# A change to a kernel

A Trainium2 kernel in Tile. Each change is traced through the code before it is run; then its result is given, and at the end why.

## The inputs

From the reference program:

~~~python
D_MODEL = 1024
BATCH = 1
SEQ = 1024
DEPTH = 1
DEC_BATCH = 1
DEC_SEQ = 64
PAST_LEN = 128
CHUNK = 64
PLE_DIM = 256
W_A = D_MODEL
N_BLOCKS_A = 16
BLOCK_A = W_A // N_BLOCKS_A
CONV_W = 4
LRU_C = 8.0
N_HEADS_B = 16
HEAD_DIM = 64
W_B = N_HEADS_B * HEAD_DIM
Q_BLOCK = 128
N_BRANCH = 2
D_IN_TOTAL = 2 * W_A + 4 * W_B + N_HEADS_B + N_BRANCH * D_MODEL
EPS = 1e-6
kernel_name = "hawk_fox_parallel_stream_step"
_drawn_inputs = setup_inputs
def setup_inputs(seed: int = 0) -> dict:
    key = jax.random.key(seed)
    ks = jax.random.split(key, 32)
    f32 = jnp.float32
    nrm = lambda k, shape, s=1.0: (jax.random.normal(k, shape, f32) * s)
    u_a = jax.random.uniform(ks[20], (DEPTH, W_A), f32, minval=0.9, maxval=0.999)
    a0 = u_a ** (1.0 / LRU_C)
    return {
        "x_prompt": nrm(ks[0], (BATCH, SEQ, D_MODEL)),
        "x_sample": nrm(ks[1], (DEC_BATCH, DEC_SEQ, D_MODEL)),
        "p_prompt": nrm(ks[2], (DEPTH, BATCH, SEQ, PLE_DIM)),
        "p_sample": nrm(ks[3], (DEPTH, DEC_BATCH, DEC_SEQ, PLE_DIM)),
        "cache_k": nrm(ks[4], (DEPTH, DEC_BATCH, PAST_LEN, N_HEADS_B, HEAD_DIM)),
        "cache_v": nrm(ks[5], (DEPTH, DEC_BATCH, PAST_LEN, N_HEADS_B, HEAD_DIM)),
        "cache_logf": jax.nn.log_sigmoid(3.0 + nrm(ks[6], (DEPTH, DEC_BATCH, PAST_LEN, N_HEADS_B))),
        "state_h": nrm(ks[7], (DEPTH, DEC_BATCH, W_A), 0.5),
        "state_conv": nrm(ks[8], (DEPTH, DEC_BATCH, CONV_W - 1, W_A)),
        "w_in": nrm(ks[9], (DEPTH, D_MODEL, D_IN_TOTAL), D_MODEL ** -0.5),
        "conv_w": nrm(ks[10], (DEPTH, CONV_W, W_A), 0.5),
        "conv_b": nrm(ks[11], (DEPTH, W_A), 0.01),
        "w_rg_a": nrm(ks[12], (DEPTH, N_BLOCKS_A, BLOCK_A, BLOCK_A), BLOCK_A ** -0.5),
        "b_rg_a": nrm(ks[13], (DEPTH, W_A), 0.01),
        "w_rg_x": nrm(ks[14], (DEPTH, N_BLOCKS_A, BLOCK_A, BLOCK_A), BLOCK_A ** -0.5),
        "b_rg_x": nrm(ks[15], (DEPTH, W_A), 0.01),
        "a_param": jnp.log(a0) - jnp.log1p(-a0),
        "b_f": 3.0 + nrm(ks[16], (DEPTH, N_HEADS_B), 0.5),
        "w_branch": nrm(ks[17], (DEPTH, N_BRANCH, W_A, D_MODEL), W_A ** -0.5),
        "w_o": nrm(ks[18], (DEPTH, D_MODEL, D_MODEL), D_MODEL ** -0.5),
        "g_pre": 1.0 + nrm(ks[19], (DEPTH, D_MODEL), 0.01),
        "g_post": 1.0 + nrm(ks[21], (DEPTH, D_MODEL), 0.01),
        "w_ple_gate": nrm(ks[22], (DEPTH, D_MODEL, D_MODEL), D_MODEL ** -0.5),
        "w_ple_proj": nrm(ks[23], (DEPTH, PLE_DIM, D_MODEL), PLE_DIM ** -0.5),
        "g_ple": 1.0 + nrm(ks[24], (DEPTH, D_MODEL), 0.01),
    }
def setup_inputs(seed=0):
    import zlib
    import numpy as np
    out = dict(_drawn_inputs(seed))
    spreads = {}
    factors = {'cache_logf': 14.419,
     'b_rg_a': 46.096,
     'b_rg_x': 42.548,
     'g_pre': 5.664,
     'g_post': 42.057,
     'g_ple': 64.0,
     'state_conv': 2.946,
     'conv_b': 5.969}
    for name, (base, spread) in spreads.items():
        noise = np.random.default_rng([zlib.crc32(name.encode()), seed]).standard_normal(out[name].shape)
        drawn = base * np.exp(spread * noise) if base else spread * noise
        out[name] = __import__('jax').numpy.asarray(drawn.astype(out[name].dtype))
    for name, factor in factors.items():
        out[name] = (out[name] * factor).astype(out[name].dtype)
    return out
~~~

## The kernel

This version passes the check below. Parts that the changes do not touch are left out, as marked.

~~~python
from collections import deque
import concourse.bass as bass
import concourse.tile as tile
from concourse import mybir
F32 = mybir.dt.float32
F32R = mybir.dt.float32r
AF = mybir.ActivationFunctionType
ALU = mybir.AluOpType
AX = mybir.AxisListType
P = 128
D = 1024
KT = D // P
SEQ = 1024
DEC = 64
T = SEQ + DEC
NBLK = SEQ // P
PAST = 128
NH = 16
HD = 64
NP = NH // 2
PLE = 256
EPS = 1e-6
NEG = -1e30
C_XA, C_GA, C_Q, C_K, C_V, C_GB, C_FL, C_MA, C_MB = (
    0, 1024, 2048, 3072, 4096, 5120, 6144, 6160, 7184)
CH = [(0, 364), (364, 364), (728, 360)]
VCH = [(0, 346), (346, 346), (692, 348)]
W_SC = 1092
GC = 364
LAT_S0, LAT_S1, LAT_T, LAT_V = 2500.0, 3200.0, 2500.0, 1500.0
AHEAD = 4000
GA_EARLY = (1, 3, 5)
LN1P = [1.0 / 15, 1.0 / 13, 1.0 / 11, 1.0 / 9, 1.0 / 7, 1.0 / 5, 1.0 / 3]
class Pool:
    def __init__(self, tc, **kw):
        self.guard = tc.tile_pool(**kw)
        self.pool = self.guard.__enter__()
    def tile(self, *a, **kw):
        return self.pool.tile(*a, **kw)
    def close(self):
        self.guard.__exit__(None, None, None)
def hybrid_step(tc, a, o):
    nc = tc.nc
    PSUM = bass.MemoryType.PSUM
    act, dve, pool, pe, sp = nc.scalar, nc.vector, nc.gpsimd, nc.tensor, nc.sync
    def sb(name, bufs=1, side=None):
        kw = {"side": side} if side else {}
        return Pool(tc, name=name, bufs=bufs, reuse_waits="tile", **kw)
    def ps(name, bufs=1):
        return Pool(tc, name=name, bufs=bufs, space=PSUM, reuse_waits="tile")
    def f(ap):
        return ap.bitcast(F32)
    def copy_act(out, in_, scale=1.0):
        act.activation(out=out, in_=in_, func=AF.Copy, scale=scale)
    def sub(eng, out, in0, in1):
        eng.tensor_tensor(out=out, in0=in0, in1=in1, op=ALU.subtract)
    dram = Pool(tc, name="dram", bufs=1, space=bass.MemoryType.DRAM)
    d_rows = dram.tile([NH, 6, SEQ], F32, name="d_rows")
    d_cs = dram.tile([2, NH, PAST + DEC], F32, name="d_cs")
    d_ma = dram.tile([KT, P, T], F32, name="d_ma")
    d_mb = dram.tile([KT, P, T], F32, name="d_mb")
    d_y = dram.tile([NP, P, T], F32, name="d_y")
    d_gb = dram.tile([KT, P, T], F32, name="d_gb")
    d_ga = dram.tile([KT, P, T], F32, name="d_ga")
    d_mix = dram.tile([KT, P, T], F32, name="d_mix")
    cst = sb("cst")
    warm = cst.tile([P, 1], F32, name="warm")
    dve.memset(warm[:, :], 1.0)
    act.activation(out=warm[:, :], in_=warm[:, :], func=AF.Sqrt)
    ident = cst.tile([P, P], F32, name="ident")
# ... lines 71 to 73 left out
    mask = cst.tile([P, P], F32, name="mask")
# ... lines 75 to 77 left out
    mask_s = cst.tile([P, PAST + DEC], F32, name="mask_s")
# ... lines 79 to 83 left out
    head_of = cst.tile([2, P], F32, name="head_of")
# ... lines 85 to 89 left out
    ones = cst.tile([P, PAST + DEC], F32, name="ones")
    pool.memset(ones[:, :], 1.0)
    vt = cst.tile([P, 96], F32, name="vt")
    sp4 = cst.tile([P, KT], F32, name="sp4")
    nsp8 = cst.tile([P, KT], F32, name="nsp8")
    fin = cst.tile([P, 8, KT], F32, name="fin")
    fl = cst.tile([P, NBLK + 1, NH], F32, name="fl")
    lp = cst.tile([P, NH], F32, name="lp")
    small = sb("small", bufs=4)
    def tiny(n, name, w=1, tag=None):
        return small.tile([P, w], F32, name=name, tag=tag or name)[:n, :]
    def rstd_of(ss, out, scale, tmp=None):
        n = ss.shape[0]
        v, y, t = tmp or [tiny(n, f"r_{c}") for c in "vyt"]
        dve.tensor_scalar(out=v, in0=ss, scalar1=scale, scalar2=EPS, op0=ALU.mult, op1=ALU.add)
        act.activation(out=y, in_=v, func=AF.Sqrt)
        dve.reciprocal(out=y, in_=y)
        dve.tensor_tensor(out=t, in0=y, in1=y, op=ALU.mult)
        dve.tensor_tensor(out=t, in0=t, in1=v, op=ALU.mult)
        dve.tensor_scalar(out=t, in0=t, scalar1=-0.5, scalar2=1.5, op0=ALU.mult, op1=ALU.add)
        dve.tensor_tensor(out=out, in0=y, in1=t, op=ALU.mult)
    def half_log1p_exp_neg_abs(pl, x, w, name):
        e, s, q = (pl.tile([P, w], F32, name=f"{name}_{k}")[:, :] for k in "esq")
# ... lines 113 to 123 left out
    def three(out, ah, al, bh, bl, start, stop):
        pe.matmul(out, ah, bh, start=start, stop=False)
        pe.matmul(out, ah, bl, start=False, stop=False)
        pe.matmul(out, al, bh, start=False, stop=stop)
    def passes(out, pairs):
        for i, ((ah, al), (bh, bl)) in enumerate(pairs):
            three(out, ah, al, bh, bl, i == 0, i == len(pairs) - 1)
    def passes_half(out, pairs):
        n = len(pairs)
        for i, (xhl, (bh, bl)) in enumerate(pairs):
            if i == 0:
                pe.matmul(out, xhl, bh, start=True, stop=False)
            pe.matmul(out[:DEC, :], xhl[:, :DEC], bl, start=False, stop=False)
            if i > 0:
                pe.matmul(out, xhl, bh, start=False, stop=(i == n - 1))
    def panel_steps(pl, wh, wl, xs, evac, chunks=CH):
        for c, (t0, n) in enumerate(chunks):
            acc = pl.tile([P, 512], F32, name="acc", tag="acc")
            for k in range(KT):
                three(acc[:, :n], wh[:, k, :], wl[:, k, :], xs[k][0][:, t0:t0 + n], xs[k][1][:, t0:t0 + n],
                      k == 0, k == KT - 1)
                if k == KT - 1:
                    evac(c, t0, n, acc[:, :n])
                yield
    def run(steps):
        for _ in steps:
            pass
# ... lines 151 to 168 left out
    def choose():
        if qk_left and may_project[0](qk_left[0]) and len(gates) <= n_gates - 2:
            p = qk_left.popleft()
            ks, qs_ = (w_in[:, c + p * P:c + (p + 1) * P] for c in (C_K, C_Q))
            return [(ks, ("k", p)), (qs_, ("q", p))]
        if gates:
            src, dst = gates.popleft()
            return [(src, ("r", dst))]
        if not qk_left and later:
            return [later.popleft()]
        return []
    def fetch(src, tag):
        raw = wpool.tile([P, KT, P], F32, name="wraw")
        tc.keep_in_program_order(sp.dma_start(raw[:, :, :], src.rearrange("(k p) n -> p k n", p=P)))
        ahead.append([tag, raw, None])
    chosen = deque()
    def look_ahead():
        while len(ahead) < 2:
            if not chosen:
                chosen.extend(choose())
            if not chosen:
                return
            fetch(*chosen.popleft())
    def split_next(eng):
        if ahead and ahead[0][2] is None:
            raw = ahead[0][1]
            wh = wpool.tile([P, KT, P], F32R, name="wh")
            wl = wpool.tile([P, KT, P], F32R, name="wl")
            copy_act(wh[:, :, :], raw[:, :, :])
            sub(eng, wl[:, :, :], raw[:, :, :], f(wh[:, :, :]))
            ahead[0][2] = (wh, wl)
    def panel(eng=None):
        look_ahead()
        if not ahead:
            return None
        split_next(eng or dve)
        tag, _, w = ahead.popleft()
        look_ahead()
        split_next(eng or dve)
        return tag, w
    def spill(dst, t0, n, z):
        s = wpool.tile([P, GC], F32, name="st")
        copy_act(s[:, :n], z)
        act.dma_start(dst[:, t0:t0 + n], s[:, :n])
    mm = ps("mm", bufs=2)
    xpool = sb("xpool")
    XH = [xpool.tile([P, 4, T], F32R, name=f"xh{g}") for g in range(2)]
    XL = [xpool.tile([P, 4, T], F32R, name=f"xl{g}") for g in range(2)]
# ... lines 217 to 220 left out
    g_pre = p1.tile([P, D], F32, name="g_pre")
    bf = p1.tile([P, NH], F32, name="bf")
    x_src = [(a["x_prompt"][b * P:(b + 1) * P, :], P, b * P) for b in range(NBLK)]
    x_src.append((a["x_sample"], DEC, SEQ))
    wvh = p1.tile([P, KT, 1040], F32R, name="wvh")
    wvl = p1.tile([P, KT, 1040], F32R, name="wvl")
    wf_raw = p1.tile([P, KT, NH], F32, name="wf_raw")
    xsl = p1.tile([P, KT, P], F32R, name="xsl")
    x_in = []
    x_nm = {}
    def load_x(b):
        src, n, _ = x_src[b]
        t = p1.tile([P, D], F32, name="x_in", tag="x_in", bufs=2)
        sp.dma_start(t[:n, :], src)
        x_in.append(t)
    def load_wv(k):
        raw = p1.tile([P, D], F32, name="wv_raw", tag="wv_raw", bufs=3)
        sp.dma_start(raw[:, :], w_in[k * P:(k + 1) * P, C_V:C_V + D])
        copy_act(wvh[:, k, :D], raw[:, :])
        sub(dve, wvl[:, k, :D], raw[:, :], f(wvh[:, k, :D]))
    def norm_x(b):
        _, n, t0 = x_src[b]
        x = x_in[b]
        xn = p1.tile([P, D], F32, name="xn", tag="xn", bufs=1)
        ss = tiny(n, "ss")
        act.activation(out=xn[:n, :], in_=x[:n, :], func=AF.Square, accum_out=ss)
        r = tiny(n, "r_r")
        rstd_of(ss, r, 1.0 / D)
        dve.scalar_tensor_tensor(out=xn[:n, :], in0=x[:n, :], scalar=r, in1=g_pre[:n, :],
                                 op0=ALU.mult, op1=ALU.mult)
        x_nm[b] = xn
    def turn_x(b):
        _, n, t0 = x_src[b]
        xn = x_nm.pop(b)
        for g in range(2):
            tp = p1t.tile([P, 4, P], F32, name="tp", tag="tp")
# ... lines 257 to 277 left out
    vec = p1.tile([96, P], F32, name="vec")
# ... lines 279 to 285 left out
    for b in range(NBLK + 1):
        _, n, t0 = x_src[b]
# ... lines 288 to 292 left out
        accs = [p1v.tile([P, 512], F32, name="vacc", tag="vacc") for _ in VCH]
        def weights(k, c):
            c0, w = VCH[c]
            return wvh[:, k, c0:c0 + w], wvl[:, k, c0:c0 + w]
        def evac_v(c):
# ... lines 298 to 300 left out
            v_sb = p1.tile([P, VCH[-1][1]], F32, name="v_sb", tag="v_sb", bufs=2)
            copy_act(v_sb[:n, :wv], acc[:n, :wv])
            if b == NBLK:
                lo = p1.tile([DEC, VCH[-1][1]], F32, name="v_lo", tag="v_lo", bufs=1)
# ... lines 305 to 311 left out
        if b == 0:
# ... lines 313 to 319 left out
            vt_p = p1t.tile([P, 4, P], F32, name="vt_p", tag="tp")
# ... lines 321 to 323 left out
        for c, (_, w) in enumerate(VCH):
# ... lines 325 to 337 left out
    tri = p1b.tile([P, P], F32, name="tri")
# ... lines 339 to 344 left out
    lf = p1b.tile([P, NBLK + 1, NH], F32, name="lf")
# ... lines 346 to 350 left out
    def gate_panel():
        (_, dst), w = panel()
        run(panel_steps(mm, *w, xs, lambda c, t0, n, z: spill(dst, t0, n, z)))
    gate_panel()
    nb = NBLK * NH
    cum_p = p1t.tile([P, 512], F32, name="cum_p", tag="tp")
    pe.matmul(cum_p[:, :nb], tri[:, :], lf2[:, :nb], start=True, stop=True)
    tot_p = p1v.tile([P, 512], F32, name="tot_p", tag="vacc")
    pe.matmul(tot_p[:, :nb], ones[:, :P], lf2[:, :nb], start=True, stop=True)
    cs_p = p1v.tile([P, 512], F32, name="cs_p", tag="vacc")
    pe.matmul(cs_p[:, :NH], tri[:, :], lp[:, :], start=True, stop=True)
    cs_p2 = p1v.tile([P, 512], F32, name="cs_p2", tag="vacc")
    pe.matmul(cs_p2[:DEC, :NH], ones[:, :DEC], lp[:, :], start=True, stop=False)
    pe.matmul(cs_p2[:DEC, :NH], tri[:DEC, :DEC], lf[:DEC, NBLK, :], start=False, stop=True)
    off = p1b.tile([P, NBLK, NH], F32, name="off")
# ... lines 366 to 368 left out
    cum = p1b.tile([P, NBLK, NH], F32, name="cum")
    cum2 = cum.rearrange("p b h -> p (b h)")
    dve.tensor_tensor(out=cum2, in0=cum_p[:, :nb], in1=off.rearrange("p b h -> p (b h)"), op=ALU.add)
    cs = p1b.tile([P, 2, NH], F32, name="cs")
# ... lines 373 to 375 left out
    for half in range(2):
        ct = p1t.tile([P, 512], F32, name="ct", tag="tp")
        for j in range(4):
            pe.transpose(ct[:NH, j * P:(j + 1) * P], cum[:, half * 4 + j, :], ident[:, :])
        cr = p1b.tile([NH, 6, 512], F32R, name="cr", tag="cr", bufs=2)
# ... lines 381 to 387 left out
    cs_t = p1t.tile([P, 512], F32, name="cs_t", tag="tp")
    pe.transpose(cs_t[:NH, :PAST], cs[:, 0, :], ident[:, :])
    pe.transpose(cs_t[:NH, PAST:PAST + DEC], cs[:DEC, 1, :], ident[:DEC, :DEC])
    cs_r = p1b.tile([NH, 2, PAST + DEC], F32, name="cs_r")
# ... lines 392 to 396 left out
    neg = p1b.tile([P, KT], F32, name="neg")
# ... lines 398 to 408 left out
    qs = p2.tile([P, P], F32, name="qs")
    pool.memset(qs[:, :], 0.0)
    diag = [tuple(p2.tile([P, 512], F32R, name=f"diag{i}{s}") for s in "hl") for i in range(2)]
# ... lines 412 to 418 left out
    def spent(ns):
        now[0] += ns
    def project_k(p):
        for j in range(2):
            h = 2 * p + j
            t = {n: p2.tile([P, SEQ], F32R, name=n, tag=n, bufs=3) for n in ("q1", "q2", "k1", "k2")}
# ... lines 425 to 427 left out
        k_t[p] = p2.tile([P, T], F32, name="k_t", tag="k_t", bufs=1)
        def evac(c, t0, n, z):
            m = min(n, SEQ - t0)
            copy_act(k_t[p][:, t0:t0 + n], z)
            for j in range(2):
                t, zj = heads[2 * p + j], z[j * HD:(j + 1) * HD, :m]
                copy_act(t["k1"][:HD, t0:t0 + m], zj)
                sub(dve, t["k2"][:HD, t0:t0 + m], zj, f(t["k1"][:HD, t0:t0 + m]))
            if c == len(CH) - 1:
                for j in range(2):
                    t = heads[2 * p + j]
                    sp.dma_start(f(t["k1"][HD:, :]), f(t["k1"][:HD, :]))
        return evac
    def project_q(p):
        def evac(c, t0, n, z):
            m = min(n, SEQ - t0)
            for j in range(2):
                t, zj = heads[2 * p + j], z[j * HD:(j + 1) * HD, :m]
                copy_act(t["q1"][:HD, t0:t0 + m], zj, HD ** -0.5)
                dve.scalar_tensor_tensor(out=t["q1"][HD:, t0:t0 + m], in0=zj, scalar=HD ** -0.5,
                                         in1=f(t["q1"][:HD, t0:t0 + m]), op0=ALU.mult, op1=ALU.subtract)
            if m < n:
                for j in range(2):
                    js = slice(j * HD, (j + 1) * HD)
                    copy_act(qs[js, js], z[js, m:n], HD ** -0.5)
            if c == len(CH) - 1:
                for j in range(2):
                    t = heads[2 * p + j]
                    sp.dma_start(f(t["q2"][:HD, :]), f(t["q1"][:HD, :]))
                qk_at[p] = now[0] + 5000.0
# ... lines 458 to 478 left out
    def load_v(p):
        raw = p2.tile([P, NBLK, P], F32, name="v_raw", tag="v_raw", bufs=1)
        sp.dma_start(raw[:, :, :], o["v_prompt"][:, p * P:(p + 1) * P].rearrange("(b q) d -> q b d", q=P))
        for j in range(2):
            vv = p2.tile([P, NBLK, 2, HD], F32R, name="vv", tag="vv", bufs=3)
            src = raw[:, :, j * HD:(j + 1) * HD]
            pool.tensor_copy(vv[:, :, 0, :], src)
            sub(pool, vv[:, :, 1, :], src, f(vv[:, :, 0, :]))
            heads_v[2 * p + j] = vv
    heads_v = {}
    smp = {}
    def load_sample(p):
        cols = slice(p * P, (p + 1) * P)
        L = PAST + DEC
        t = {n: p2.tile(s, F32, name=n, tag=n, bufs=1) for n, s in
             (("kc", [P, P]), ("vc", [P, P]), ("vn", [DEC, P]), ("ckr", [2, L]), ("cqr", [1, P]))}
        sp.dma_start(t["kc"][:, :], a["cache_k"][:, cols])
        sp.dma_start(t["vc"][:, :], a["cache_v"][:, cols])
        sp.dma_start(t["vn"][:, :], o["v_sample"][:, cols])
        sp.dma_start(t["ckr"][:, :], d_cs[1, 2 * p:2 * p + 2, :])
        sp.dma_start(t["cqr"].rearrange("o (h t) -> o h t", h=2), d_cs[0:1, 2 * p:2 * p + 2, PAST:])
        smp[p] = t
    def scores(h, q2, par, pr):
# ... lines 502 to 506 left out
        s = p2s.tile([P, 1024 if big else 512], F32, name="s2" if big else "s1", tag="s2" if big else "s1")
# ... lines 508 to 533 left out
    def turn(u, g, q2, pr):
        tp = p2t.tile([P, 512], F32, name="tp2", tag="tp2")
# ... lines 536 to 541 left out
        else:
            th = p2.tile([P, 512], F32R, name="th", tag="th", bufs=2)
            tl = p2.tile([P, 512], F32R, name="tl", tag="tl", bufs=2)
# ... lines 545 to 553 left out
    def values(u, g, h, q2):
        vv = heads_v[h]
        if g == 0:
            pvs[u] = p2v.tile([P, 512], F32, name="pv", tag="pv")
# ... lines 558 to 566 left out
        if g == q2:
            lo = p2.tile([HD, 256], F32, name="lo", tag="lo", bufs=1)
            y = p2.tile([HD, 256], F32, name="y", tag="y", bufs=2)
# ... lines 570 to 573 left out
    def keys_out(p, g):
        bs = range(4 * g, min(4 * g + 4, NBLK + 1))
        tp = p2t.tile([P, 512], F32, name="tpk", tag="tp2")
        st = p2.tile([P, 512], F32, name="k_st", tag="k_st", bufs=1)
# ... lines 578 to 589 left out
    LS = PAST + DEC
    def sample_keys(p):
        t = smp[p]
        t["ks"] = p2.tile([P, LS], F32, name="ks", tag="ks", bufs=1)
        tp = p2t.tile([P, 512], F32, name="tps", tag="tp2")
        pe.transpose(tp[:, :P], t["kc"][:, :], ident[:, :])
        spent(109.0)
        copy_act(t["ks"][:, :PAST], tp[:, :P])
        pool.tensor_copy(t["ks"][:, PAST:], k_t[p][:, SEQ:])
    def sample_scores(p):
        t = smp[p]
        s = p2s.tile([P, 512], F32, name="s1", tag="s1")
# ... lines 602 to 609 left out
        pr = t["pr"] = p2.tile([P, LS], F32, name="prs", tag="prs", bufs=1)
# ... lines 611 to 613 left out
    def sample_turn(p):
        t = smp[p]
        pr = t["pr"]
        tp = p2t.tile([P, 512], F32, name="tps2", tag="tp2")
        pe.transpose(tp[:, :P], pr[:, :PAST], ident[:, :])
        pe.transpose(tp[:DEC, P:2 * P], pr[:, PAST:], ident[:, :])
        spent(218.0)
        pt = t["pt"] = p2.tile([P, 2, P], F32, name="pts", tag="pts", bufs=1)
        copy_act(pt[:, 0, :], tp[:, :P])
        copy_act(pt[:DEC, 1, :], tp[:DEC, P:2 * P])
    def sample_values(p):
        t = smp.pop(p)
        pv = p2v.tile([P, 512], F32, name="pvs", tag="pv")
        pe.matmul(pv[:, :P], t["vc"][:, :], t["pt"][:, 0, :], start=True, stop=False)
        pe.matmul(pv[:, :P], t["vn"][:, :], t["pt"][:DEC, 1, :], start=False, stop=True)
        spent(440.0)
        ys = p2.tile([P, DEC], F32, name="ys", tag="ys", bufs=1)
        for j in range(2):
            js = slice(j * HD, (j + 1) * HD)
            dve.tensor_copy(ys[js, :], pv[js, js])
        sp.dma_start(d_y[p][:, SEQ:], ys[:, :])
    units = [(h, q2) for h in range(NH) for q2 in (0, 3, 1, 2)]
    U = len(units)
    UP = 8
# ... lines 638 to 682 left out
    def go(step):
        kind, x, i = step
        if kind == "s":
            h, q2 = units[x]
            big = q2 >= 2
            if i == 0:
                prs[x] = [p2.tile([P, 1024 if big else 512], F32, name="pb" if big else "pm",
# ... lines 690 to 724 left out
    def buffers_free(p):
        return p == 0 or all(x in done for x in (("s", UP * (p - 1) + 3, 1), ("ss", p - 1, 0), ("ko", p - 1, 2)))
# ... lines 727 to 730 left out
    while s_q or t_q or v_q:
# ... lines 732 to 740 left out
        elif not next(fill, False):
            at, best = min((r, i) for i, r in ((i, ready(q[0])) for i, q in enumerate((s_q, v_q, t_q)) if q)
                           if r is not None)
            now[0] = max(now[0], at)
# ... lines 745 to 748 left out
    p2.close()
    mm.close()
    mm = ps("mm8", bufs=5)
    ypool = sb("ypool", side="right")
    ya = [(ypool.tile([P, T], F32R, name=f"yah{k}"), ypool.tile([P, T], F32R, name=f"yal{k}")) for k in range(KT)]
    p3 = sb("p3")
    us, gws = {}, {}
    def cv(v, k):
        return vt[:, v + k:v + k + 1]
    def recur_in(k):
        raw = p3.tile([P, 2, P], F32, name="g_raw")
        gh = p3.tile([P, 2, P], F32R, name="g_h")
        gl = p3.tile([P, 2, P], F32R, name="g_l")
        pool.memset(raw[:, :, :], 0.0)
        for i, name in enumerate(("w_rg_a", "w_rg_x")):
            for j in range(2):
                js = slice(j * HD, (j + 1) * HD)
                sp.dma_start(raw[js, i, js], a[name][2 * k + j])
        xp = p3.tile([P, W_SC + 3], F32, name="xp")
        pool.memset(xp[:, 0:3], 0.0)
        pool.memset(xp[:, W_SC + 2:W_SC + 3], 0.0)
        hist = vt[:, V_HIST:V_HIST + 24].rearrange("p (j k) -> p j k", k=KT)
        pool.tensor_copy(xp[:, SEQ + 3:SEQ + 6], hist[:, :, k])
        def evac(c, t0, n, z):
            m = min(n, SEQ - t0)
            copy_act(xp[:, t0 + 3:t0 + 3 + m], z[:, :m])
            if m < n:
                copy_act(xp[:, SEQ + 6:SEQ + 6 + DEC], z[:, m:n])
        tag, w = panel()
        assert tag == ("x", k)
        run(panel_steps(mm, *w, xs, evac))
        copy_act(gh[:, :, :], raw[:, :, :])
        sub(pool, gl[:, :, :], raw[:, :, :], f(gh[:, :, :]))
        pool.tensor_copy(fin[:, 0:3, k], xp[:, SEQ:SEQ + 3])
        pool.tensor_copy(fin[:, 3:6, k], xp[:, W_SC - 1:W_SC + 2])
        u = p3.tile([P, W_SC], F32, name="u")
        dve.tensor_scalar(out=u[:, :], in0=xp[:, 0:W_SC], scalar1=cv(V_CW, k), scalar2=cv(V_CB, k),
                          op0=ALU.mult, op1=ALU.add)
        for tap in range(1, 4):
            dve.scalar_tensor_tensor(out=u[:, :], in0=xp[:, tap:tap + W_SC], scalar=cv(V_CW + tap * KT, k),
                                     in1=u[:, :], op0=ALU.mult, op1=ALU.add)
        uh = p3.tile([P, W_SC], F32R, name="uh")
        ul = p3.tile([P, W_SC], F32R, name="ul")
        copy_act(uh[:, :], u[:, :])
        sub(dve, ul[:, :], u[:, :], f(uh[:, :]))
        us[k], gws[k] = (u, uh, ul), (gh, gl)
    def recur(k):
        col = slice(k, k + 1)
        (u, uh, ul), (gh, gl) = us.pop(k), gws.pop(k)
        r = p3.tile([P, W_SC], F32, name="r")
        x = p3.tile([P, W_SC], F32, name="x")
        for i, (dst, bias) in enumerate(((r, V_BA), (x, V_BX))):
            for c in range(3):
                cs_ = slice(c * GC, (c + 1) * GC)
                acc = mm.tile([P, 512], F32, name="gacc", tag="acc")
                three(acc[:, :GC], gh[:, i, :], gl[:, i, :], uh[:, cs_], ul[:, cs_], True, True)
                act.activation(out=dst[:, cs_], in_=acc[:, :GC], func=AF.Sigmoid, bias=cv(bias, k))
        e = p3.tile([P, W_SC], F32, name="e")
        act.activation(out=e[:, :], in_=r[:, :], func=AF.Exp, scale=nsp8[:, col])
        act.activation(out=r[:, :], in_=r[:, :], func=AF.Tanh, scale=sp4[:, col])
        pool.tensor_tensor(out=x[:, :], in0=x[:, :], in1=u[:, :], op=ALU.mult)
        q = u
        act.activation(out=q[:, :], in_=r[:, :], func=AF.Sqrt)
        dve.scalar_tensor_tensor(out=r[:, :], in0=e[:, :], scalar=1.0, in1=r[:, :], op0=ALU.add, op1=ALU.mult)
        dve.tensor_scalar(out=r[:, :], in0=r[:, :], scalar1=-1.0, scalar2=1.0, op0=ALU.mult, op1=ALU.add)
        dve.scalar_tensor_tensor(out=q[:, :], in0=e[:, :], scalar=1.0, in1=q[:, :], op0=ALU.add, op1=ALU.mult)
        dve.tensor_tensor(out=x[:, :], in0=x[:, :], in1=q[:, :], op=ALU.mult)
        pool.memset(r[:, SEQ:SEQ + 3], 0.0)
        pool.tensor_copy(x[:, SEQ + 2:SEQ + 3], cv(V_H0, k))
        dve.tensor_tensor_scan(out=e[:, :], data0=r[:, :], data1=x[:, :], initial=0.0, op0=ALU.mult, op1=ALU.add)
        pool.tensor_copy(fin[:, 6, col], e[:, SEQ - 1:SEQ])
        pool.tensor_copy(fin[:, 7, col], e[:, W_SC - 2:W_SC - 1])
        states[k] = e
    states, silus = {}, {}
    def own_gate(k):
        sg = silus[k] = p3.tile([P, T], F32, name="sg")
        def evac(c, t0, n, z):
            c_ = slice(t0, t0 + n)
            act.activation(out=sg[:, c_], in_=z, func=AF.Sigmoid)
            dve.tensor_tensor(out=sg[:, c_], in0=z, in1=sg[:, c_], op=ALU.mult)
        if k in GA_EARLY:
            sp.dma_start(sg[:, :], d_ga[k])
            for t0, n in CH:
                s = wpool.tile([P, GC], F32, name="st")
                act.activation(out=s[:, :n], in_=sg[:, t0:t0 + n], func=AF.Sigmoid)
                dve.tensor_tensor(out=sg[:, t0:t0 + n], in0=s[:, :n], in1=sg[:, t0:t0 + n], op=ALU.mult)
            return
        tag, w = panel()
        assert tag == ("g", k)
        run(panel_steps(mm, *w, xs, evac))
    def recur_out(k):
        e, sg = states.pop(k), silus.pop(k)
        dve.tensor_tensor(out=sg[:, :SEQ], in0=e[:, :SEQ], in1=sg[:, :SEQ], op=ALU.mult)
        dve.tensor_tensor(out=sg[:, SEQ:], in0=e[:, SEQ + 3:SEQ + 3 + DEC], in1=sg[:, SEQ:], op=ALU.mult)
        copy_act(ya[k][0][:, :], sg[:, :])
        sub(dve, ya[k][1][:, :], sg[:, :], f(ya[k][0][:, :]))
    class Held:
        def __init__(self, want, tag, xs):
            got, self.w = panel()
            assert got == want
            self.xs = xs
            self.accs = [mm.tile([P, 512], F32, name=tag, tag=tag, **({"bufs": 3} if tag == "held" else {}))
                         for _ in CH]
        def part(self, ks, evac=None):
            for c, (t0, n) in enumerate(CH):
                for k in ks:
                    three(self.accs[c][:, :n], self.w[0][:, k, :], self.w[1][:, k, :],
                          self.xs[k][0][:, t0:t0 + n], self.xs[k][1][:, t0:t0 + n], k == 0, k == KT - 1)
                if evac:
                    evac(c, t0, n, self.accs[c][:, :n])
    recur_in(0)
    for k in range(KT - 1):
        recur_in(k + 1)
        recur(k)
        own_gate(k)
# ... lines 864 to 870 left out
    recur_out(k)
    first.append(Held(("a", 1), "acc", ya))
    first[1].part(range(k))
    p3.close()
    xpool.close()
    ybpool = sb("ybpool")
    yb = [tuple(ybpool.tile([P, T], F32R, name=f"yb{i}{k}") for i in "hl") for k in range(KT)]
    p4 = sb("p4", bufs=2)
    def branch_b(k):
        t = p4.tile([P, T], F32, name="yb_in")
        z = p4.tile([P, T], F32, name="gb_in")
        s = p4.tile([P, T], F32, name="gb_s", bufs=1)
        sp.dma_start(t[:, :], d_y[k])
        sp.dma_start(z[:, :], d_gb[k])
        act.activation(out=s[:, :], in_=z[:, :], func=AF.Sigmoid)
        pool.tensor_tensor(out=t[:, :], in0=t[:, :], in1=z[:, :], op=ALU.mult)
        dve.tensor_tensor(out=t[:, :], in0=t[:, :], in1=s[:, :], op=ALU.mult)
        h, l = yb[k]
        copy_act(h[:, :], t[:, :])
        sub(dve, l[:, :], t[:, :], f(h[:, :]))
    def gate_in(pl, src):
        g = pl.tile([P, T], F32, name="gate", tag="gate", bufs=2)
        sp.dma_start(g[:, :], src)
        act.activation(out=g[:, :], in_=g[:, :], func=AF.Sigmoid)
        return g
    g_next = gate_in(p4, d_ma[0])
    for of in range(KT):
# ... lines 898 to 900 left out
        def evac_a(c, t0, n, z):
            s = wpool.tile([P, GC], F32, name="st")
            dve.tensor_tensor(out=s[:, :n], in0=z, in1=g[:, t0:t0 + n], op=ALU.mult)
            sp.dma_start(d_mix[of][:, t0:t0 + n], s[:, :n])
# ... lines 905 to 911 left out
        if of == 2:
            ft_p = mm.tile([P, 512], F32, name="ft_p", tag="acc")
            pe.transpose(ft_p[:64, :P], fin.rearrange("p s k -> p (s k)"), ident[:, :])
            ft = p4.tile([64, P], F32, name="ft", bufs=1)
# ... lines 916 to 922 left out
    NQ = 4
    QW = D // NQ
# ... lines 925 to 927 left out
    mix = [tuple(mxpool.tile([P, T], F32R, name=f"mx{i}{of}") for i in "hl") for of in range(KT)]
    def mix_in(of):
        g = gate_in(p5, d_mb[of])
        m = p5.tile([P, T], F32, name="ma_in", tag="ma_in", bufs=2)
        sp.dma_start(m[:, :], d_mix[of])
        return g, m
    def quarter(pl, raws, src, q):
        wh = pl.tile([P, KT, QW], F32R, name="wqh", tag="wqh")
        wl = pl.tile([P, KT, QW], F32R, name="wql", tag="wql")
        for i in range(2):
            ks_ = slice(4 * i, 4 * i + 4)
            raw = raws.tile([P, KT, P], F32, name="wraw", tag="wraw", bufs=2).rearrange("p (k a) n -> p k (a n)", a=2)
            sp.dma_start(raw, src[4 * i * P:(4 * i + 4) * P, q * QW:(q + 1) * QW].rearrange("(k p) n -> p k n", p=P))
            copy_act(wh[:, ks_, :], raw)
            sub(dve, wl[:, ks_, :], raw, f(wh[:, ks_, :]))
        return wh, wl
    m_next = mix_in(0)
    wo = []
    for of in range(KT):
# ... lines 947 to 949 left out
        def evac_b(c, t0, n, z):
            s = wpool.tile([P, GC], F32, name="st")
            c_ = slice(t0, t0 + n)
            dve.tensor_tensor(out=s[:, :n], in0=z, in1=g[:, c_], op=ALU.mult)
            dve.tensor_tensor(out=s[:, :n], in0=s[:, :n], in1=ma_[:, c_], op=ALU.add)
            copy_act(mix[of][0][:, c_], s[:, :n])
            sub(dve, mix[of][1][:, c_], s[:, :n], f(mix[of][0][:, c_]))
        tag, w = panel()
        assert tag == ("b", of)
        if of == KT - 1:
            wo.append(quarter(wq0, wpool, a["w_o"], 0))
        run(panel_steps(mm, *w, yb, evac_b))
    p5.close()
    ybpool.close()
    wpool.close()
    hpool = sb("hpool")
    wq = sb("wq", bufs=3)
    tpool = sb("tpool")
    p6 = sb("p6")
    hs = [hpool.tile([P, D], F32, name=f"h{b}") for b in range(NBLK + 1)]
    ssq = hpool.tile([P, NBLK + 1, NQ], F32, name="ssq")
    pool.memset(ssq[DEC:, NBLK, :], 1.0)
    rs6 = hpool.tile([P, 4, NBLK + 1], F32, name="rs6")
    g_post = hpool.tile([P, D], F32, name="g_post")
    sp.dma_start(g_post[:, :], a["g_post"].partition_broadcast(P))
    wo.append(quarter(wq, p6, a["w_o"], 1))
    mxs = p6.tile([P, KT, P], F32R, name="mxs")
    for k in range(KT):
# ... lines 978 to 980 left out
    def turn_h(b, pl, psum):
        _, n, t0 = x_src[b]
        pin = pl.tile([P, PLE], F32, name="pe_in", tag="pe_in")
        sp.dma_start(pin[:n, :], a["p_prompt"][t0:t0 + n, :] if b < NBLK else a["p_sample"])
        th = pl.tile([P, 10, P], F32R, name="hth", tag="hth")
        tl = pl.tile([P, 10, P], F32R, name="htl", tag="htl")
        for g in range(3):
            ks_ = range(4 * g, min(4 * g + 4, 10))
            tp = psum.tile([P, 4, P], F32, name="tp7", tag="acc")
            for i, k in enumerate(ks_):
                src = hs[b][:n, k * P:(k + 1) * P] if k < KT else pin[:n, (k - KT) * P:(k - KT + 1) * P]
                pe.transpose(tp[:, i, :n], src, ident[:n, :n])
            k_ = slice(ks_[0], ks_[0] + len(ks_))
            t = tp[:, :len(ks_), :n]
            h, l = th[:, k_, :n], (tl[:, k_, :n] if n == P else th[:, k_, DEC:])
            copy_act(h, t)
            sub(dve, l, t, f(h))
        ops[b] = (th, tl)
    def rstd_post(b0, b1):
        v, y, t, r = (rs6[:, i, b0:b1] for i in range(4))
        dve.tensor_reduce(out=r, in_=ssq[:, b0:b1, :], axis=AX.X, op=ALU.add)
        rstd_of(r, r, 1.0 / D, (v, y, t))
    x_res = {}
    def load_res(b, pl):
        src, n, _ = x_src[b]
        x = x_res[b] = pl.tile([P, D], F32, name="x6", tag="x6")
        sp.dma_start(x[:n, :], src)
    def post_norm(b):
        n = x_src[b][1]
        hb, x = hs[b][:n, :], x_res.pop(b)
        dve.scalar_tensor_tensor(out=hb, in0=hb, scalar=rs6[:n, 3, b:b + 1], in1=g_post[:n, :],
                                 op0=ALU.mult, op1=ALU.mult)
        dve.tensor_tensor(out=hb, in0=hb, in1=x[:n, :], op=ALU.add)
    wg = []
    load_res(0, p6)
    for q in range(NQ):
        if q == 0:
            wo.append(quarter(wq, p6, a["w_o"], 2))
        elif q == 1:
            wo.append(quarter(wq, p6, a["w_o"], 3))
            wg.append(quarter(wq0, p6, a["w_ple_gate"], 0))
        else:
            wg.append(quarter(wq, p6, a["w_ple_gate"], q - 1))
        wh, wl = wo[q]
        qc = slice(q * QW, (q + 1) * QW)
        for b in range(NBLK + 1):
            _, n, t0 = x_src[b]
            acc = mm.tile([P, 512], F32, name="acc6", tag="acc")
            pairs = [(wh[:, k, :], wl[:, k, :]) for k in range(KT)]
            if n == P:
                passes(acc[:, :QW], [((mix[k][0][:, t0:t0 + n], mix[k][1][:, t0:t0 + n]), pairs[k])
                                     for k in range(KT)])
                dve.tensor_copy(hs[b][:, qc], acc[:, :QW])
            else:
                passes_half(acc[:, :QW], [(mxs[:, k, :], pairs[k]) for k in range(KT)])
                lo = p6.tile([DEC, QW], F32, name="lo6")
                copy_act(lo[:, :], acc[DEC:, :QW])
                dve.tensor_tensor(out=hs[b][:n, qc], in0=acc[:n, :QW], in1=lo[:, :], op=ALU.add)
            jk = p6.tile([P, QW], F32, name="junk", tag="junk", bufs=2)
            act.activation(out=jk[:n, :], in_=hs[b][:n, qc], func=AF.Square, accum_out=ssq[:n, b, q:q + 1])
            if q == NQ - 1:
                if b == 1:
                    rstd_post(0, 2)
                    post_norm(0)
                    load_res(1, p6)
                elif b == 4:
                    post_norm(1)
                    turn_h(0, tpool, mm)
    p6.close()
    mxpool.close()
    p7 = sb("p7", bufs=2)
    rstd_post(2, NBLK + 1)
    load_res(2, p7)
    load_res(3, p7)
    wg.append(quarter(wq, p7, a["w_ple_gate"], 3))
    g_ple = p7.tile([P, D], F32, name="g_ple", bufs=1)
    sp.dma_start(g_ple[:, :], a["g_ple"].partition_broadcast(P))
    pr_raw = p7.tile([P, 2, D], F32, name="pr_raw", bufs=1)
    wph = p7.tile([P, 2, D], F32R, name="wph", bufs=1)
    wpl = p7.tile([P, 2, D], F32R, name="wpl", bufs=1)
# ... lines 1061 to 1063 left out
    def product(b, acc, k0, pairs):
        th, tl = ops[b]
        _, n, _ = x_src[b]
        if n == P:
            passes(acc, [((th[:, k0 + k, :], tl[:, k0 + k, :]), w) for k, w in enumerate(pairs)])
            return acc
        passes_half(acc, [(th[:, k0 + k, :], w) for k, w in enumerate(pairs)])
        lo = p7.tile([DEC, QW], F32, name="lo7")
        copy_act(lo[:, :], acc[DEC:, :])
        dve.tensor_tensor(out=lo[:, :], in0=acc[:n, :], in1=lo[:, :], op=ALU.add)
        return lo
    for b in range(NBLK + 1):
        _, n, t0 = x_src[b]
        ple = p7.tile([P, D], F32, name="ple")
        pb = ple[:n, :]
        ss4 = p7.tile([P, NQ], F32, name="ss4")[:n, :]
        def gate_q(q):
            acc = mm.tile([P, 512], F32, name="acc7", tag="acc")
            z = product(b, acc[:, :QW], 0, [(wg[q][0][:, k, :], wg[q][1][:, k, :]) for k in range(KT)])
            act.activation(out=ple[:n, q * QW:(q + 1) * QW], in_=z[:n, :], func=AF.Sigmoid)
        def proj_q(q):
            qc = slice(q * QW, (q + 1) * QW)
            acc = mm.tile([P, 512], F32, name="acc7p", tag="acc")
            z = product(b, acc[:, :QW], KT, [(wph[:, k, qc], wpl[:, k, qc]) for k in range(2)])
            return lambda: dve.tensor_tensor(out=ple[:n, qc], in0=z[:n, :], in1=ple[:n, qc], op=ALU.mult)
        if b < NBLK:
            for q in range(NQ):
                gate_q(q)
                if q == 1:
                    if b + 2 <= NBLK:
                        post_norm(b + 2)
                        if b + 4 <= NBLK:
                            load_res(b + 4, p7)
                    turn_h(b + 1, p7, mm)
            for q in range(NQ):
                proj_q(q)()
            jk = p7.tile([P, D], F32, name="junk7", bufs=1)
            act.activation(out=jk[:n, :], in_=pb, func=AF.Square, accum_out=ss4[:, 0:1])
            ss = ss4[:, 0:1]
        else:
            for q in range(NQ):
                qc = slice(q * QW, (q + 1) * QW)
                times = proj_q(q)
                gate_q(q)
                times()
                jk = p7.tile([P, D], F32, name="junk7", bufs=1)
                act.activation(out=jk[:n, qc], in_=ple[:n, qc], func=AF.Square, accum_out=ss4[:, q:q + 1])
            ss = tiny(n, "ss")
            dve.tensor_reduce(out=ss, in_=ss4, axis=AX.X, op=ALU.add)
        r = tiny(n, "r_r")
        rstd_of(ss, r, 1.0 / D)
        parts = 1 if b < NBLK else 2
        for i in range(parts):
            c = slice(i * D // parts, (i + 1) * D // parts)
            dve.scalar_tensor_tensor(out=ple[:n, c], in0=ple[:n, c], scalar=r, in1=g_ple[:n, c],
                                     op0=ALU.mult, op1=ALU.mult)
            dve.tensor_tensor(out=ple[:n, c], in0=ple[:n, c], in1=hs[b][:n, c], op=ALU.add)
            sp.dma_start(o["y_prompt"][t0:t0 + n, c] if b < NBLK else o["y_sample"][:, c], ple[:n, c])
    order.__exit__(None, None, None)
    p7.close()
    tpool.close()
    wq.close()
    hpool.close()
    wq0.close()
    mm.close()
    small.close()
    cst.close()
    dram.close()
_VIEWS = {
    "x_prompt": (SEQ, D), "x_sample": (DEC, D), "p_prompt": (SEQ, PLE), "p_sample": (DEC, PLE),
    "cache_k": (PAST, D), "cache_v": (PAST, D), "cache_logf": (PAST, NH),
    "state_h": (KT, P), "state_conv": (3 * KT, P), "w_in": (D, 8208), "conv_w": (4 * KT, P),
# ... lines 1136 to 1139 left out
_OUTS = [
# ... lines 1141 to 1148 left out
def kernel(**inputs):
# ... lines 1150 to 1154 left out
    for name, shape in _VIEWS.items():
        x = _np.ascontiguousarray(inputs[name]).reshape(shape)
        arrays[f"in_{name}"] = x
        ins[name] = nc.dram_tensor(f"in_{name}", shape, mybir.dt.from_np(x.dtype), kind="ExternalInput").ap()
    for name, shape, _ in _OUTS:
        outs[name] = nc.dram_tensor(f"out_{name}", shape, F32, kind="ExternalOutput").ap()
# ... lines 1161 to 1165 left out
~~~

## The check

Each version is built for the chip and then run in the instruction-level simulator with its race detector on. The run must end, and the outputs must be finite and agree with the reference within bounds. A version can fail by a data race, a semaphore race, a deadlock, NaN or inf, wrong values, a read of memory that it has not written, or a refusal by the build. The simulator fills memory that was never written with NaN and refuses most reads of bytes that still belong to an earlier tile. Tile gives a tile its slot at its first write; tiles of one tag take their slots in the order in which the code first writes them, while other ready work may be reordered; a deadlock over slots is found when the kernel is built. The race detector takes semaphore waits and drains, with what follows from them, as order. Queue order serves between TensorE's matmuls and transposes, except in the row-tile case below; on another engine it does not order a compute instruction's write after an earlier compute instruction's read, whatever the distance. It also counts as data races, when nothing orders them, two engines on one PSUM bank and 32-partition quadrant, reads included; two matmuls from different row tiles of one tiling mode into one bank and quadrant; and two Pool instructions in which different Q7 cores both read or both write the same 16 partitions, the cores being counted from each operand's start partition. A wait on an engine's compute instruction covers its earlier compute instructions. Most reads of SBUF or PSUM bytes last written under another tensor's name are refused, padding included.

## Change 1, to the kernel above

~~~diff
--- before.py
+++ after.py
@@ -752,7 +752,7 @@
     ypool = sb("ypool", side="right")
     ya = [(ypool.tile([P, T], F32R, name=f"yah{k}"), ypool.tile([P, T], F32R, name=f"yal{k}")) for k in range(KT)]
     p3 = sb("p3")
-    us, gws = {}, {}
+    xps, us, gws = {}, {}, {}
     def cv(v, k):
         return vt[:, v + k:v + k + 1]
     def recur_in(k):
@@ -777,6 +777,9 @@
         tag, w = panel()
         assert tag == ("x", k)
         run(panel_steps(mm, *w, xs, evac))
+        xps[k] = xp, raw, gh, gl
+    def convolve(k):
+        xp, raw, gh, gl = xps.pop(k)
         copy_act(gh[:, :, :], raw[:, :, :])
         sub(pool, gl[:, :, :], raw[:, :, :], f(gh[:, :, :]))
         pool.tensor_copy(fin[:, 0:3, k], xp[:, SEQ:SEQ + 3])
@@ -788,7 +791,7 @@
             dve.scalar_tensor_tensor(out=u[:, :], in0=xp[:, tap:tap + W_SC], scalar=cv(V_CW + tap * KT, k),
                                      in1=u[:, :], op0=ALU.mult, op1=ALU.add)
         uh = p3.tile([P, W_SC], F32R, name="uh")
-        ul = p3.tile([P, W_SC], F32R, name="ul")
+        ul = p3.tile([P, W_SC], F32R, name="ul", tag="ul")
         copy_act(uh[:, :], u[:, :])
         sub(dve, ul[:, :], u[:, :], f(uh[:, :]))
         us[k], gws[k] = (u, uh, ul), (gh, gl)
@@ -807,7 +810,7 @@
         act.activation(out=e[:, :], in_=r[:, :], func=AF.Exp, scale=nsp8[:, col])
         act.activation(out=r[:, :], in_=r[:, :], func=AF.Tanh, scale=sp4[:, col])
         pool.tensor_tensor(out=x[:, :], in0=x[:, :], in1=u[:, :], op=ALU.mult)
-        q = u
+        q = p3.tile([P, W_SC], F32, name="q", tag="ul")
         act.activation(out=q[:, :], in_=r[:, :], func=AF.Sqrt)
         dve.scalar_tensor_tensor(out=r[:, :], in0=e[:, :], scalar=1.0, in1=r[:, :], op0=ALU.add, op1=ALU.mult)
         dve.tensor_scalar(out=r[:, :], in0=r[:, :], scalar1=-1.0, scalar2=1.0, op0=ALU.mult, op1=ALU.add)
@@ -857,9 +860,11 @@
                 if evac:
                     evac(c, t0, n, self.accs[c][:, :n])
     recur_in(0)
+    convolve(0)
     for k in range(KT - 1):
         recur_in(k + 1)
         recur(k)
+        convolve(k + 1)
         own_gate(k)
         recur_out(k)
     k = KT - 1
@@ -962,6 +967,7 @@
     p5.close()
     ybpool.close()
     wpool.close()
+    B7 = [0, NBLK] + list(range(1, NBLK))
     hpool = sb("hpool")
     wq = sb("wq", bufs=3)
     tpool = sb("tpool")
@@ -978,10 +984,14 @@
         for i in range(2):
             pool.tensor_copy(mxs[:, k, i * DEC:(i + 1) * DEC], f(mix[k][i][:, SEQ:]))
     ops = {}
+    pins = {}
+    def load_pin(b):
+        _, n, t0 = x_src[b]
+        pin = pins[b] = tpool.tile([P, PLE], F32, name="pe_in", tag="pe_in", bufs=2)
+        sp.dma_start(pin[:n, :], a["p_prompt"][t0:t0 + n, :] if b < NBLK else a["p_sample"])
     def turn_h(b, pl, psum):
-        _, n, t0 = x_src[b]
-        pin = pl.tile([P, PLE], F32, name="pe_in", tag="pe_in")
-        sp.dma_start(pin[:n, :], a["p_prompt"][t0:t0 + n, :] if b < NBLK else a["p_sample"])
+        n = x_src[b][1]
+        pin = pins.pop(b)
         th = pl.tile([P, 10, P], F32R, name="hth", tag="hth")
         tl = pl.tile([P, 10, P], F32R, name="htl", tag="htl")
         for g in range(3):
@@ -1013,6 +1023,8 @@
         dve.tensor_tensor(out=hb, in0=hb, in1=x[:n, :], op=ALU.add)
     wg = []
     load_res(0, p6)
+    load_pin(B7[0])
+    load_pin(B7[1])
     for q in range(NQ):
         if q == 0:
             wo.append(quarter(wq, p6, a["w_o"], 2))
@@ -1036,22 +1048,21 @@
                 lo = p6.tile([DEC, QW], F32, name="lo6")
                 copy_act(lo[:, :], acc[DEC:, :QW])
                 dve.tensor_tensor(out=hs[b][:n, qc], in0=acc[:n, :QW], in1=lo[:, :], op=ALU.add)
-            jk = p6.tile([P, QW], F32, name="junk", tag="junk", bufs=2)
+            jk = p6.tile([P, QW], F32, name="junk", tag="junk", bufs=1)
             act.activation(out=jk[:n, :], in_=hs[b][:n, qc], func=AF.Square, accum_out=ssq[:n, b, q:q + 1])
             if q == NQ - 1:
                 if b == 1:
                     rstd_post(0, 2)
                     post_norm(0)
-                    load_res(1, p6)
                 elif b == 4:
-                    post_norm(1)
                     turn_h(0, tpool, mm)
     p6.close()
     mxpool.close()
     p7 = sb("p7", bufs=2)
     rstd_post(2, NBLK + 1)
-    load_res(2, p7)
-    load_res(3, p7)
+    load_res(B7[1], p7)
+    load_res(B7[2], p7)
+    post_norm(B7[1])
     wg.append(quarter(wq, p7, a["w_ple_gate"], 3))
     g_ple = p7.tile([P, D], F32, name="g_ple", bufs=1)
     sp.dma_start(g_ple[:, :], a["g_ple"].partition_broadcast(P))
@@ -1072,11 +1083,11 @@
         copy_act(lo[:, :], acc[DEC:, :])
         dve.tensor_tensor(out=lo[:, :], in0=acc[:n, :], in1=lo[:, :], op=ALU.add)
         return lo
-    for b in range(NBLK + 1):
+    for i7, b in enumerate(B7):
         _, n, t0 = x_src[b]
         ple = p7.tile([P, D], F32, name="ple")
-        pb = ple[:n, :]
-        ss4 = p7.tile([P, NQ], F32, name="ss4")[:n, :]
+        pb, hb = ple[:n, :], hs[b][:n, :]
+        y_out = o["y_prompt"][t0:t0 + n, :] if b < NBLK else o["y_sample"]
         def gate_q(q):
             acc = mm.tile([P, 512], F32, name="acc7", tag="acc")
             z = product(b, acc[:, :QW], 0, [(wg[q][0][:, k, :], wg[q][1][:, k, :]) for k in range(KT)])
@@ -1086,39 +1097,46 @@
             acc = mm.tile([P, 512], F32, name="acc7p", tag="acc")
             z = product(b, acc[:, :QW], KT, [(wph[:, k, qc], wpl[:, k, qc]) for k in range(2)])
             return lambda: dve.tensor_tensor(out=ple[:n, qc], in0=z[:n, :], in1=ple[:n, qc], op=ALU.mult)
-        if b < NBLK:
+        ss, r = tiny(n, "ss"), tiny(n, "r_r")
+        if i7 < NBLK:
             for q in range(NQ):
                 gate_q(q)
                 if q == 1:
-                    if b + 2 <= NBLK:
-                        post_norm(b + 2)
-                        if b + 4 <= NBLK:
-                            load_res(b + 4, p7)
-                    turn_h(b + 1, p7, mm)
+                    if i7 + 2 <= NBLK:
+                        post_norm(B7[i7 + 2])
+                        load_pin(B7[i7 + 2])
+                        if i7 + 3 <= NBLK:
+                            load_res(B7[i7 + 3], p7)
+                    turn_h(B7[i7 + 1], p7, mm)
             for q in range(NQ):
                 proj_q(q)()
             jk = p7.tile([P, D], F32, name="junk7", bufs=1)
-            act.activation(out=jk[:n, :], in_=pb, func=AF.Square, accum_out=ss4[:, 0:1])
-            ss = ss4[:, 0:1]
-        else:
-            for q in range(NQ):
-                qc = slice(q * QW, (q + 1) * QW)
-                times = proj_q(q)
-                gate_q(q)
-                times()
-                jk = p7.tile([P, D], F32, name="junk7", bufs=1)
-                act.activation(out=jk[:n, qc], in_=ple[:n, qc], func=AF.Square, accum_out=ss4[:, q:q + 1])
-            ss = tiny(n, "ss")
-            dve.tensor_reduce(out=ss, in_=ss4, axis=AX.X, op=ALU.add)
-        r = tiny(n, "r_r")
+            act.activation(out=jk[:n, :], in_=pb, func=AF.Square, accum_out=ss)
+            rstd_of(ss, r, 1.0 / D)
+            dve.scalar_tensor_tensor(out=pb, in0=pb, scalar=r, in1=g_ple[:n, :], op0=ALU.mult, op1=ALU.mult)
+            dve.tensor_tensor(out=pb, in0=pb, in1=hb, op=ALU.add)
+            sp.dma_start(y_out, pb)
+            continue
+        pg = p7.tile([P, D], F32, name="junk7", bufs=1)
+        ss4 = p7.tile([P, NQ], F32, name="ss4")
+        times = []
+        for q in range(NQ):
+            times.append(proj_q(q))
+        for q in range(NQ):
+            qc = slice(q * QW, (q + 1) * QW)
+            gate_q(q)
+            times[q]()
+            pool.tensor_tensor(out=pg[:n, qc], in0=ple[:n, qc], in1=g_ple[:n, qc], op=ALU.mult)
+            sq = p7.tile([P, QW], F32, name="lo7s", bufs=1)
+            dve.tensor_tensor_reduce(out=sq[:n, :], in0=ple[:n, qc], in1=ple[:n, qc], scale=1.0, scalar=0.0,
+                                     op0=ALU.mult, op1=ALU.add, accum_out=ss4[:n, q:q + 1])
+        act.activation(out=warm[:, :], in_=warm[:, :], func=AF.Sqrt)
+        dve.tensor_reduce(out=ss, in_=ss4[:n, :], axis=AX.X, op=ALU.add)
         rstd_of(ss, r, 1.0 / D)
-        parts = 1 if b < NBLK else 2
-        for i in range(parts):
-            c = slice(i * D // parts, (i + 1) * D // parts)
-            dve.scalar_tensor_tensor(out=ple[:n, c], in0=ple[:n, c], scalar=r, in1=g_ple[:n, c],
-                                     op0=ALU.mult, op1=ALU.mult)
-            dve.tensor_tensor(out=ple[:n, c], in0=ple[:n, c], in1=hs[b][:n, c], op=ALU.add)
-            sp.dma_start(o["y_prompt"][t0:t0 + n, c] if b < NBLK else o["y_sample"][:, c], ple[:n, c])
+        for i in range(2):
+            c = slice(i * D // 2, (i + 1) * D // 2)
+            dve.scalar_tensor_tensor(out=ple[:n, c], in0=pg[:n, c], scalar=r, in1=hb[:, c], op0=ALU.mult, op1=ALU.add)
+            sp.dma_start(y_out[:, c], ple[:n, c])
     order.__exit__(None, None, None)
     p7.close()
     tpool.close()
~~~

### Trace

1. Hunks in order.
- `xps` added; `recur_in` split, the tail becomes `convolve(k)` (p3 tags g_raw, g_h, g_l, xp, u, uh, ul; all bufs=1).
- `ul` gets `tag="ul"`; `q` becomes a new tile on tag `ul`.
- `convolve(0)` is called before the loop, and the loop calls `convolve(k + 1)` after `recur(k)`.
- `B7 = [0, 8, 1, ..., 7]`; `load_pin` moves `pe_in` to tpool with bufs=2; `turn_h` pops `pins`.
- Phase 6: `junk` bufs=1; `load_res(1)` and `post_norm(1)` removed.
- Phase 7 start: `load_res(8)`, `load_res(1)`, `post_norm(8)`.
- Phase 7 loop runs over B7; the last trip uses `pg`, `times`, `sq`, a `warm` Sqrt, and PSUM tag `acc` of `mm` (bufs=5).

2. Phase 3 slots, tag `ul` (one slot). First-write order: ul(0), q(0), ul(1), q(1). Can q(0) wait on something behind it? ul(0) is read only by the `three(...)` gate matmuls in `recur(0)`, which come before `act.activation(out=q...)`. q(0) is last read by `dve.tensor_tensor(out=x, in0=x, in1=q)`, and ul(1) is written in `convolve(1)`, called after `recur(0)`. The chain is linear. q is written whole by the Sqrt before it is read.

3. Phase 3, the other tags. `recur_in(1)` writes xp(1) and raw(1); xp(0) and raw(0) are last read in `convolve(0)`, written earlier. u(1), uh(1), gh(1) and gl(1) are written in `convolve(1)`, after every reader of the k=0 tiles in `recur(0)`. Middle trip k=3: recur_in(4), recur(3), convolve(4), with xp(3) freed by convolve(3) on the previous trip. Last trip k=6 runs convolve(7), so `us[7]` exists for the lines after the loop, which are left out. No tag is added, so the space in p3 is unchanged.

4. `pe_in`, two slots. Loads: pin0, pin8 before phase 6; pin B7[i7+2] on trips i7=0..6. `turn_h(0)` in phase 6 pops pin0. Trip 0 loads pin1 into pin0's slot, then `turn_h(8)`. Trip 1 loads pin2, whose slot belonged to pin8, freed on trip 0, then `turn_h(1)`. Trip 6 loads pin7 and turns 6. Trip 7 turns B7[8]=7. Each pop finds its entry. tpool grows by 1 KiB and `junk` gives 1 KiB back.

5. `x6` in p7, two slots. x8 and x1 are loaded, and `post_norm(8)` frees x8. Trip 0 runs post_norm(1) and load_res(2). Trip 1 runs post_norm(2) and load_res(3). Trip 5 runs post_norm(6) and load_res(B7[8]=7). Trip 6 runs post_norm(7), and 9 > 8 skips the load. Blocks 0 (phase 6), 8, and 1..7 are each normed once, and each before its `turn_h`. `rs6[:,3,1]` comes from `rstd_post(0, 2)` and `rs6[:,3,8]` from `rstd_post(2, 9)`, both earlier.

6. `hth`/`htl` in p7, bufs=2. `turn_h(8)` on trip 0, `turn_h(1)` on trip 1, `turn_h(2)` on trip 2 takes block 8's `hth` slot, whose last readers sit in trip 1. For n=64 `tl` is never written, and `product` does not read it on the `passes_half` path.

7. Trip 1 (b=8, n=64) now takes the `i7 < NBLK` branch. `product` returns `lo` (tag lo7, bufs=2). In `gate_q` the Sigmoid consumes it at once, and `proj_q(q)()` multiplies at once. `ss`, `r`, `jk[:n]`, `pb`, `hb` and `y_out = o["y_sample"]` are all 64 rows. All four columns of `ple[:64]` are written by the gates before the multiplies.

8. Last trip, i7=8, b=7, n=128, so `product` returns the PSUM `acc` itself. Lines:
`times.append(proj_q(q))` for q=0..3 writes four `acc7p` tiles P0..P3 on tag `acc`, each released only by `times[q]()`.
`gate_q(q)` writes `acc7` G_q, released by its Sigmoid.
Do the slots suffice? The tag has `mm = ps("mm8", bufs=5)`; the `held` tag has its own 3, so 5+3 = 8 banks. First-write order: P0, P1, P2, P3, G0, G1, G2, G3.
- P0..P3 take four slots once trip 7's accumulators are released; those readers (Sigmoids, multiplies, turn_h copies) do not depend on trip 8.
- G0 takes the fifth. Sigmoid(G0) writes `ple[:, 0:256]` and frees G0; `times[0]()` reads P0 and `ple` and frees P0.
- G1 needs one slot. G0's is free once its Sigmoid has run. G2 has a slot at the latest once Sigmoid(G1) has run. G3 has one at the latest once Sigmoid(G2) has run.
Peak holding is exactly five, so no cycle forms. With n=64 the held object would be `lo7` with two slots, but the last block is 7, not 8.

9. Operands on the last trip. `pool.tensor_tensor(out=pg, in0=ple, in1=g_ple)` has only SBUF operands, all starting at partition 0, which GpSimd may use. `pg` reuses tag junk7 (bufs=1) after trip 7's Square, and all four quarters are written before the final `scalar_tensor_tensor` reads them. `times[q]` takes one PSUM input and one SBUF input; the Trainium skill, PSUM — Partial Sum Buffer, allows a Vector instruction one PSUM tensor input. G and P tiles are distinct live tiles on distinct banks, so the ACT Sigmoid and DVE multiply do not share a bank.

10. `dve.tensor_tensor_reduce(... accum_out=ss4[:n, q:q + 1])`. Both inputs are the same SBUF slice at partition 0, and output and accumulator are fp32, so low-precision accumulation does not arise. With scale 1.0 and scalar 0.0 it forms the row sum of squares. Whether the builder takes this exact signature is not visible, and the Trainium skill does not say. `ss4` columns 0..3 are each written before `tensor_reduce` reads them. `sq` has one slot, rewritten four times in order on DVE.

11. Values. Old: ple·r·g_ple + h. New: pg·r + hb with pg = ple·g_ple, and r from the sum of squares of ple after `times[q]`. The Pool read of `ple[:, qc]` precedes the final write `ple[:n, c]`, since that write reads `pg`, the output of those Pool instructions. `warm` was set to 1.0 at the start and sqrt(1) stays finite; `cst` is still open.

12. Space in phase 7. Added: lo7s 1 KiB. Removed: p7's `pe_in` at 2 × 1 KiB; tpool's `pe_in` grows from 1 to 2 KiB. The net change is about zero.

13. Weighing. No slot cycle, unwritten read or value change appears in the printed lines. The riskiest new access is holding P0..P3 while the gates run, closed by `bufs=5` on `mm8` and by Sigmoid(G0) freeing G0's slot. The remaining doubts are the builder's acceptance of `tensor_tensor_reduce` and the SBUF total in phase 6. The forecast is a pass.

Verdict before the run: it passes the check (chance of passing: 70 in 100).

### Result

The version passed the check.

## Why change 1 passed

A near version deadlocked:

~~~text
DeadlockException: Deadlock detected!
Tile g_raw_10741 (needed by I-10744, InstMemset from kernel.py::762) is waiting for a slot of tag 'g_raw' (without tag= or offset=, a tile's tag is its name) of pool 'p3' (bufs=1); all of that tag's slots are held by g_raw_10569.
Tile sg_10726 (needed by I-10727, InstDMACopy from kernel.py::830) is waiting for a slot of tag 'sg' (without tag= or offset=, a tile's tag is its name) of pool 'p3' (bufs=1); all of that tag's slots are held by sg_10477.
[cut]
~~~

From that version to this one:

~~~diff
--- before.py
+++ after.py
@@ -753,5 +753,5 @@
     ya = [(ypool.tile([P, T], F32R, name=f"yah{k}"), ypool.tile([P, T], F32R, name=f"yal{k}")) for k in range(KT)]
     p3 = sb("p3")
-    us, gws = {}, {}
+    xps, us, gws = {}, {}, {}
     def cv(v, k):
         return vt[:, v + k:v + k + 1]
@@ -778,4 +778,7 @@
         assert tag == ("x", k)
         run(panel_steps(mm, *w, xs, evac))
+        xps[k] = xp, raw, gh, gl
+    def convolve(k):
+        xp, raw, gh, gl = xps.pop(k)
         copy_act(gh[:, :, :], raw[:, :, :])
         sub(pool, gl[:, :, :], raw[:, :, :], f(gh[:, :, :]))
@@ -858,7 +861,9 @@
                     evac(c, t0, n, self.accs[c][:, :n])
     recur_in(0)
+    convolve(0)
     for k in range(KT - 1):
         recur_in(k + 1)
         recur(k)
+        convolve(k + 1)
         own_gate(k)
         recur_out(k)
~~~

The easiest place to break is the one-slot tag `ul` in `p3`. Change 1 turns `q = u` into `q = p3.tile([P, W_SC], F32, name="q", tag="ul")`. The deciding rule comes from the check: tiles of one tag are first written in code order, and each needs the slot released.

The near version kept the convolution inside `recur_in`, and the loop calls `recur_in(k + 1)` before `recur(k)`. The order on the tag became ul(0), ul(1), q(0). ul(1) is written by `sub(dve, ul, u, f(uh))` and needs u(1). u(1) needs u(0) released, and u(0) is last read by `pool.tensor_tensor(out=x, in0=x, in1=u)` in `recur(0)`. q(0) must then wait for ul(1)'s readers, the gate matmuls of `recur(1)`. Those are six accumulations on tag `acc`, which has five slots, so the sixth needs one of their Sigmoids to run. The Sigmoids write r(1) and x(1), whose single slots are held by r(0) and x(0) until the scan of `recur(0)`, and that scan needs q(0). That is a cycle.

The message is cut, and its printed part names no tile of tag `ul`; its two waits fit as consequences of that cycle. An `sg` tile is released only by `recur_out`, which needs the scan's output. A `g_raw` tile is released only after the copies into `g_h` and `g_l`, whose slots the previous block's gate matmuls hold. In the kernel above, `q = u` added no tile to the tag, which protected the same loop order.

Here `convolve(k + 1)` follows `recur(k)`. The order becomes ul(0), q(0), ul(1), and each tile's readers precede the next first write. The pass is a simulator result; the chip is not run.

The trace in hindsight. Step 2 decided it: it set out the order ul(0), q(0), ul(1) and tied it to `convolve(1)` following `recur(0)`. Step 8's count of five `acc` slots also held. Step 3 leaned on left-out lines after the loop, and step 8 on the left-out user of the `held` tag for its 5+3 banks. Step 10 left the `tensor_tensor_reduce` signature open, and step 13 left the phase 6 SBUF total open. The build and run settle both for the simulator.

To carry over. When a new tile joins an existing one-slot tag in a loop that prefetches trip k+1 before finishing trip k, list that tag's first writes in code order. Check that no tile's release needs a later tile on the same tag.
